# A change to a kernel

A Trainium2 kernel in raw Bass. Each change is traced through the code before it is run; then its result is given, and at the end why.

## The inputs

From the reference program:

~~~python
D_MODEL = 1024
BATCH = 1
SEQ = 512
DEPTH = 2
CHUNK = 64
EPS = 1e-6
D_FF = 2816
SSD_HEADS = 8
SSD_HEAD_DIM = 64
SSD_INNER = SSD_HEADS * SSD_HEAD_DIM
SSD_GROUPS = 2
SSD_STATE = 128
SSD_CONV = 4
SSD_XBC = SSD_INNER + 2 * SSD_GROUPS * SSD_STATE
SSD_HPG = SSD_HEADS // SSD_GROUPS
S5_WIDTH = 512
S5_GROUP = 16
S5_GROUPS = S5_WIDTH // S5_GROUP
S5_STATE = 64
ATT_HEADS = 8
ATT_HEAD_DIM = 64
ATT_WIDTH = ATT_HEADS * ATT_HEAD_DIM
LEFT_CHUNKS = 8
BAND_CHUNKS = LEFT_CHUNKS + 1
BAND = BAND_CHUNKS * CHUNK
MAX_REL = 128
POOL_WINDOWS = (2, 4, 8, 16)
POOL_GROUPS = len(POOL_WINDOWS)
POOL_WIDTH = 512
POOL_GROUP = POOL_WIDTH // POOL_GROUPS
POOL_MAX = max(POOL_WINDOWS)
EVEN_IN = SSD_INNER + SSD_XBC + SSD_HEADS + S5_WIDTH
EVEN_OUT = SSD_INNER + S5_WIDTH
ODD_IN = 3 * ATT_WIDTH + POOL_WIDTH
ODD_OUT = ATT_WIDTH + POOL_WIDTH
N_EVEN = (DEPTH + 1) // 2
N_ODD = DEPTH // 2
DEPTH_2 = 1
HEAD_DIM = 64
N_HEADS = 8
DILATED_GROUPS = ((128, 1), (512, 4), (2048, 16))
def setup_inputs(seed=0):
    out = dict(first_inputs(seed))
    for name, value in second_inputs(seed + 1).items():
        if name != "x":
            out[name + "_2"] = value
    return out
def setup_inputs(seed=0):
    import zlib
    import numpy as np
    out = dict(_drawn_inputs(seed))
    spreads = {}
    factors = {'ssd_conv_b': 2.951,
     'ssd_d': 6.791,
     's5_a_re': 64.0,
     's5_b_re': 2.771,
     's5_b_im': 2.811,
     's5_c_re': 2.834,
     's5_c_im': 2.799,
     's5_b_glu': 8.0,
     'attn_q_norm': 8.0,
     'attn_k_norm': 8.0,
     'attn_rel_bias': 8.0,
     'conv_b_2': 8.0,
     'conv_ln_g_2': 8.0,
     'conv_ln_b_2': 31.849,
     'ln1_b_2': 2.768,
     'ln2_b_2': 2.884}
    for name, (base, spread) in spreads.items():
        noise = np.random.default_rng([zlib.crc32(name.encode()), seed]).standard_normal(out[name].shape)
        drawn = base * np.exp(spread * noise) if base else spread * noise
        out[name] = jnp.asarray(drawn.astype(out[name].dtype))
    for name, factor in factors.items():
        out[name] = (out[name] * factor).astype(out[name].dtype)
    return out
~~~

## The kernel

This version passes the check below. Parts that the changes do not touch are left out, as marked.

~~~python
from contextlib import ExitStack, contextmanager
import numpy as np
import concourse.bass as bass
from concourse import mybir
F32 = mybir.dt.float32
F32R = mybir.dt.float32r
ALU = mybir.AluOpType
ACT = mybir.ActivationFunctionType
AX = mybir.AxisListType
P = 128
S = 512
D = 1024
# ... lines 13 to 31 left out
    def __init__(self, kc, src, x, k0, bank, start=True, stop=True):
        self.kc, self.src, self.x, self.k0 = kc, src, x, k0
        self.bank, self.start, self.stop = bank, start, stop
# ... lines 35 to 67 left out
class Core:
# ... lines 69 to 89 left out
        self.PS = ctx.enter_context(nc.psum_tensor("PS", [P, 8, 512], F32))
# ... lines 91 to 100 left out
    def sem(self, name):
        return (self.stage_sems or self.ctx).enter_context(self.nc.semaphore(self.tag(name)))
# ... lines 103 to 237 left out
        for _ in range(n):
# ... lines 239 to 345 left out
def feed(co, name, x=None):
# ... lines 347 to 353 left out
def copy_stage(co, st, reads, scaled=False, loads=()):
# ... lines 355 to 361 left out
        def _(sp):
            co.load(sp, st)
            if loads:
                sp.wait_ge(arrived, 16 * len(loads))
        @block.tensor
        def _(pe):
            if scale:
                scale.pe(pe)
            co.multiply(pe, st, bank_free)
        @block.gpsimd
        def _(pool):
            for to, src in loads:
                pool.dma_start(to, src).then_inc(arrived, 16)
        @block.scalar
        def _(act):
            act.sem_inc(bank_free, 4)
            def read(i, c):
                if reads and reads(i, c)[0] == "act":
                    co.wait_units(act, st, i, c)
                    reads(i, c)[1](one(co.PS, c)).then_inc(bank_free, 1)
            co.run(act, st, co.split_hi, read, (lambda: scale.act(act)) if scale else None)
        @block.vector
        def _(dve):
            def read(i, c):
                if reads and reads(i, c)[0] == "dve":
                    co.wait_units(dve, st, i, c)
                    reads(i, c)[1](one(co.PS, c)).then_inc(bank_free, 1)
            co.run(dve, st, co.split_lo, read, (lambda: scale.dve(dve)) if scale else None)
# ... lines 390 to 401 left out
    def __init__(self, co, ctx, st, banks, alpha, beta, gain, SQ=None, split=True):
        name = co.tag("res")
        self.co, self.st, self.banks, self.alpha, self.beta, self.gain, self.split = co, st, banks, alpha, beta, gain, split
# ... lines 405 to 409 left out
        co.summed_before = self.scale.summed if self.scale else None
# ... lines 411 to 420 left out
        co, v = self.co, self.co.nc.vector
# ... lines 422 to 432 left out
        co, v = self.co, self.co.nc.vector
# ... lines 434 to 441 left out
        co = self.co
# ... lines 443 to 452 left out
        co = self.co
# ... lines 454 to 468 left out
class NormedResidual:
# ... lines 470 to 474 left out
    def __init__(self, co, st, banks, alpha, beta, gain, bias, rows, parts=None, by_pool=()):
        assert beta == 1.0
        self.co, self.st, self.banks, self.alpha = co, st, banks, alpha
# ... lines 478 to 532 left out
    def pe_tail(self, pe):
        PS, X = self.co.PS, self.co.X
# ... lines 535 to 540 left out
        def turned(bank, tile):
# ... lines 542 to 562 left out
        for _ in range(n):
            self.co.nc.tensor.matmul(self.co.PS[:, self.IDLE, 0:P], self.co.ones[:], self.co.ones[:], start=True, stop=True)
    def begin_pair(self, pe, nxt):
        co = self.co
        both = DC - 3
# ... lines 568 to 570 left out
        co.begin_unit(pe, nxt, 0, range(both, DC), None, self.parted, first=False)
        co.begin_unit(pe, nxt, 1, range(both, DC), first=False)
# ... lines 573 to 577 left out
        co, v = self.co, self.co.nc.vector
# ... lines 579 to 618 left out
        co = self.co
# ... lines 620 to 650 left out
        co, k = self.co, self.bias + c
# ... lines 652 to 672 left out
        self.co.nc.scalar.activation(self.root, self.var, ACT.Sqrt, bias=self.co.cols[:, k:k + 1]).then_inc(self.rooted, 1)
# ... lines 674 to 681 left out
        self.co.nc.scalar.activation(x, x, ACT.Identity, bias=self.co.cols[:, k:k + 1]).then_inc(self.biased, 1)
# ... lines 683 to 685 left out
        self.co = co
        self.summed, self.rooted, self.ready = (co.sem(f"{name}_{s}") for s in ("summed", "rooted", "ready"))
    def pe(self, pe):
        co = self.co
        co.nc.tensor.matmul(co.PS[:, 7, :], co.ones[:], co.SS[:], start=True, stop=True).then_inc(self.summed, 1)
    def act(self, act):
        co, k = self.co, self.co.rms_eps
# ... lines 693 to 696 left out
        co = self.co
# ... lines 698 to 703 left out
def ffn(co, up, down, half, alpha, gain, normed=True, split=True, keep=None, cols=None, norm=None):
# ... lines 705 to 728 left out
        block = ctx.enter_context(co.block())
        @block.sync
        def _(sp):
            if tables:
                tables.load(sp)
            co.load(sp, up)
            co.load(sp, down)
            if norm:
                for c in range(DC):
                    sp.wait_ge(res.biased, c + 1)
                    sp.dma_start(co.dram["out"][c * P:(c + 1) * P, :], co.X[:, c, :]).then_inc(out_stored, 16)
                sp.wait_ge(out_stored, 16 * DC)
        @block.tensor
        def _(pe):
            if scale:
                scale.pe(pe)
            co.multiply(pe, up, banks_free, between=(lambda n: tables.pe(pe, n)) if tables else None)
            if norm:
                co.multiply(pe, down, res.bank_free, (g_ready, [HALF, FC] * 2),
                            between=lambda n: res.pe(pe, n // 2) if n % 2 else None)
                res.pe_tail(pe)
            else:
                co.multiply(pe, down, res.bank_free, (g_ready, [HALF, FC] * 2))
                res.begin_next(pe)
        @block.gpsimd
        def _(pool):
            if scale:
                pool.wait_ge(scale.summed, 1)
            if tables:
                tables.pool(pool)
            res.pool(pool)
            if keep is not None:
                for n in range(DC):
                    pool.wait_ge(res.bank_free, 2 + n + 1)
                    pool.dma_start(keep[:, n, :], co.X[:, n, :]).then_inc(kept, 16)
                pool.wait_ge(kept, 16 * DC)
# ... lines 765 to 830 left out
def add_stage(co, st, alpha, gain, split=True):
# ... lines 832 to 834 left out
        block = ctx.enter_context(co.block())
        @block.sync
        def _(sp):
            co.load(sp, st)
        @block.tensor
        def _(pe):
            co.multiply(pe, st, res.bank_free)
            res.begin_next(pe)
        @block.gpsimd
        def _(pool):
            res.pool(pool)
        @block.scalar
        def _(act):
            co.run(act, st, co.split_hi, lambda i, c: res.act(act, i, c), unrolled=True,
                   middle=(lambda: res.scale.act(act)) if res.scale else None, ahead=st.begun)
        @block.vector
        def _(dve):
            dve.sem_inc(res.bank_free, 4)
            co.run(dve, st, co.split_lo, lambda i, c: res.dve(dve, i, c), unrolled=True,
                   middle=(lambda: res.scale.dve(dve)) if res.scale else None, ahead=st.begun)
# ... lines 855 to 861 left out
        def _(sp):
            co.load(sp, st)
        @block.tensor
        def _(pe):
            co.multiply(pe, st, res.bank_free, between=lambda n: res.pe(pe, n))
            res.pe_tail(pe)
            res.begin_pair(pe, nxt)
        @block.gpsimd
        def _(pool):
            res.pool(pool)
            pool.wait_ge(co.lo_ready, nxt.base + 1)
            pool.wait_ge(co.hi_ready, nxt.base + 2)
            nc.gpsimd.tensor_sub(co.wl[1][:, 0:DC * P], co.raw[1][:, 0:DC * P],
                                 co.wh[1][:, 0:DC * P].bitcast(F32)).then_inc(co.lo_ready, 1)
            res.part_by_pool(pool)
        @block.scalar
        def _(act):
            for j in range(RAW):
                co.split_hi(act, st, 1, j)
                if j >= 2:
                    res.act(act, j + 2)
            co.split_hi(act, nxt, 0, 0)
            res.act(act, 6)
            res.act_table(act)
            res.act(act, 7)
            res.act_copy(act)
            co.split_hi(act, nxt, 0, 1)
            res.act_root(act)
            for c in range(DC):
                res.act_round(act, c)
                if c in res.POOLED:
                    res.add_bias(act, c, res.rounded)
            co.split_hi(act, nxt, 0, 2)
            for c in range(DC):
                if c not in res.POOLED:
                    res.add_bias(act, c, res.parted)
            co.split_hi(act, nxt, 0, 3)
# ... lines 899 to 939 left out
def enter(co, gain):
    nc, d = co.nc, co.dram
    st = co.stages[0]
    with ExitStack() as ctx:
# ... lines 944 to 948 left out
        co.summed_before = scale.summed
        block = ctx.enter_context(co.block())
        @block.sync
        def _(sp):
            sp.dma_start(co.cols[:], d["cols"]).then_inc(loaded, 16)
            co.load_unit(sp, st, 0, 0)
            for c in range(DC):
                sp.dma_start(co.X[:, c, :], d["xT"][c * P:(c + 1) * P, :]).then_inc(arrived[c], 16)
            for j in range(1, RAW):
                co.load_unit(sp, st, 0, j)
            sp.wait_ge(loaded, 16)
            for k, table in enumerate(co.mats):
                sp.dma_start(table[:], d["mats"][:, k * P:(k + 1) * P]).then_inc(loaded, 16)
            for j in range(RAW - 1):
                co.load_unit(sp, st, 1, j)
            sp.wait_ge(loaded, 16 + 16 * len(co.mats))
        @block.gpsimd
        def _(pool):
            nc.gpsimd.memset(co.ones[:], 1.0).then_inc(added, 1)
        @block.tensor
        def _(pe):
            pe.sem_inc(co.unit_done, SPLIT)
            def summed(pe):
                pe.wait_ge(added, DC)
                scale.pe(pe)
            co.begin_stage(pe, st, parted, lambda pe, bank: None, summed, 1)
        @block.scalar
        def _(act):
            def square(c):
                nc.scalar.activation(SQ[:, c], co.X[:, c], ACT.Square).then_inc(squared, 1)
            co.split_hi(act, st, 0, 0)
            act.wait_ge(loaded, 16)
            for c in range(DC):
                act.wait_ge(arrived[c], 16)
                nc.scalar.activation(co.Hh[:, c], co.X[:, c], ACT.Copy,
                                     scale=co.cols[:, gain + c:gain + c + 1]).then_inc(rounded, 1)
            co.split_hi(act, st, 0, 1)
            for c in range(4):
                square(c)
            co.split_hi(act, st, 0, 2)
            for c in range(4, DC):
                square(c)
            co.split_hi(act, st, 0, 3)
            scale.act(act)
        @block.vector
        def _(dve):
            v = nc.vector
            def add(c):
                dve.wait_ge(squared, c + 1)
                dve.wait_ge(added, c)
                v.tensor_add(co.SS[:], SQ[:, 0] if c == 1 else co.SS[:], SQ[:, c]).then_inc(added, 1)
            co.split_lo(dve, st, 0, 0)
            dve.wait_ge(loaded, 16)
            for c in range(DC):
                dve.wait_ge(arrived[c], 16)
                dve.wait_ge(rounded, c + 1)
                v.scalar_tensor_tensor(co.Hl[:, c], co.X[:, c], co.cols[:, gain + c:gain + c + 1],
                                       co.Hh[:, c].bitcast(F32), ALU.mult, ALU.subtract).then_inc(parted, 1)
            co.split_lo(dve, st, 0, 1)
            for c in range(1, 4):
                add(c)
            co.split_lo(dve, st, 0, 2)
            for c in range(4, DC):
                add(c)
            co.split_lo(dve, st, 0, 3)
            scale.dve(dve)
# ... lines 1015 to 1017 left out
class StepSizes:
    def __init__(self, co, ROW, C, AC, cols):
        self.co, self.ROW, self.AC, self.cols = co, ROW, AC, cols
        self.ready, self.turned, self.exped, self.pooled = (
            co.sem(f"dt_{s}") for s in ("ready", "turned", "exped", "pooled"))
        self.steps = 0
# ... lines 1024 to 1027 left out
    def step(self, dve, ins):
        self.steps += 1
        ins.then_inc(self.ready, 1)
        dve.wait_ge(self.ready, self.steps)
    def take(self, dve):
        co = self.co
        self.step(dve, co.nc.vector.tensor_mul(self.ROW, co.PS[0:SSD_H, DT_BANK, :], co.RS[0:SSD_H, :]))
    def turn(self, pe):
        co = self.co
# ... lines 1037 to 1040 left out
        m.then_inc(self.turned, 1)
    def begin(self, dve):
# ... lines 1043 to 1046 left out
        dve.wait_ge(self.turned, 1)
# ... lines 1048 to 1086 left out
        co, a = self.co, self.rows[6]
# ... lines 1088 to 1102 left out
def even_input(co, stages, U, U8, Z, XB, XC, ROW, SZ, AC, XDT, CB, TOE, cols, loads):
    nc = co.nc
    st_u, st_x, st_bc, st_z = stages
    (bank_free, u_taken, z_taken, z_active, taken, tapped0, tapped, activated, cols_done, cols_read, x_done,
     x_read, cb_done, diagonal, cb_read, cut_off) = (
        co.sem(f"ein_{s}") for s in ("bank_free", "u_taken", "z_taken", "z_active", "taken", "tapped0",
# ... lines 1109 to 1116 left out
    with co.block() as block:
        @block.sync
        def _(sp):
            for st in stages:
                co.load(sp, st)
# ... lines 1122 to 1162 left out
        def _(pool):
            d = co.dram["s5_u"]
            nc.gpsimd.memset(TOE[:, 0:BL - 1, :], 0.0).then_inc(toe_zeroed, 1)
            for c in range(4):
                pool.wait_ge(u_taken, c + 1)
                pool.dma_start(d[c * P:(c + 1) * P], U[:, c]).then_inc(u_stored, 16)
            pool.wait_ge(u_stored, 16 * 4)
            by_lag = d.rearrange("(g i) l b -> l i g b", i=16)
            for m in range(BL):
                pool.dma_start(U8[16 * m:16 * m + 16], by_lag[BL - 1 - m]).then_inc(u_in, 16)
            for to, src in loads:
                pool.dma_start(to, src).then_inc(arrived, 16)
            sizes.series(pool)
            pool.wait_ge(toe_zeroed, 1)
            for m in range(BL):
                pool.dma_start(TOE[16 * m:16 * m + 16, BL - 1 - m:BL, :], table[:, 0:m + 1, :]).then_inc(toe_in, 16)
            pool.wait_ge(u_in, 16 * BL)
            pool.wait_ge(arrived, 16 * len(loads))
            pool.wait_ge(toe_in, 16 * BL)
        @block.scalar
        def _(act):
# ... lines 1184 to 1194 left out
            def copy_products(g):
                for t in range(TT):
                    act.wait_ge(cb_done, g * TT + t + 1)
                    m = nc.scalar.activation(CB[:, g, t * P:(t + 1) * P], co.PS[:, CB_BANK[t], 0:P], ACT.Copy)
                    if t < TT - 1:
                        m.then_inc(diagonal, 1)
                        m = nc.scalar.activation(CB[:, g, OFF[t]:OFF[t] + S - (t + 1) * P],
                                                 co.PS[:, CB_BANK[t], P:S - t * P], ACT.Copy)
# ... lines 1203 to 1286 left out
class S5Tables:
    def __init__(self, co, EX, cols):
        self.co, self.cols = co, cols
# ... lines 1290 to 1302 left out
        (self.ready, self.acted, self.phased, self.folded, self.cosine, self.e_made, self.e_turned, self.e_evicted,
         self.f_made, self.k_evicted) = (co.sem(f"s5t_{s}") for s in (
# ... lines 1305 to 1307 left out
        self.steps = 0
    def step(self, dve, ins):
        self.steps += 1
        ins.then_inc(self.ready, 1)
        dve.wait_ge(self.ready, self.steps)
# ... lines 1313 to 1350 left out
    def act(self, act, n):
        a = self.co.nc.scalar
        ar, ai, dt, mag, ang, ph, sn, cs, _, t1, t2, den, fre, fim, phh, phl = self.rows
# ... lines 1354 to 1378 left out
        if 13 <= n <= 20:
# ... lines 1380 to 1383 left out
            a.activation(self.DV[k % 2], self.co.PS[:, 6, :], ACT.Copy).then_inc(self.e_evicted, 1)
            if k == 7:
                a.activation(self.KT, self.co.PS[:, 7, :], ACT.Copy).then_inc(self.k_evicted, 1)
# ... lines 1387 to 1533 left out
def states_and_heads(co, U, YL, GD, DRIVE, OUT, TOE, V, AC, XDT, CB, XC, Z, st, PARTS, M, cols):
    nc = co.nc
    d = co.dram
    with ExitStack() as ctx:
# ... lines 1538 to 1552 left out
        z_taken, z_active, cut_off = (co.sem(f"sh_{s}") for s in ("z_taken", "z_active", "cut_off"))
        arrived = [co.sem(f"sh_arrived{q}") for q in range(4)]
        OUT_BANK = (3, 3, 3, 0)
        (cleared, decayed, driven, copied, swapped, first, turned, scanned, swapped_back, backed, out_done,
         evicted, out_turned, squared, own, spread, seg_ready, lower, powered, weighted, y_done, skipped, gated, added, gelued) = (
            co.sem(f"sh_{s}") for s in (
                "cleared", "decayed", "driven", "copied", "swapped", "first", "turned", "scanned",
                "swapped_back", "backed", "out_done", "evicted", "out_turned", "squared", "own", "spread", "seg_ready", "lower", "powered", "weighted",
                "y_done", "skipped", "gated", "added", "gelued"))
        (summed, rooted, inverted, laid, g_rounded, g_parted, normed, rounded, parted, gates, y_gated) = (
            co.sem(f"fin_{s}") for s in ("summed", "rooted", "inverted", "laid", "g_rounded", "g_parted",
                                         "normed", "rounded", "parted", "gates", "y_gated"))
        restored = co.soft_sem("fin_restored")
        block = ctx.enter_context(co.block())
        @block.gpsimd
        def _(pool):
            nc.gpsimd.memset(DEC[:, :, :, 0:1], 0.0).then_inc(cleared, 1)
            nc.gpsimd.memset(SB[:, :, :, 0:1], 0.0).then_inc(cleared, 1)
            for c in range(3):
                pool.wait_ge(g_rounded, c + 1)
                nc.gpsimd.tensor_sub(PARTS[1][:, c, :], T5[:, c, :], PARTS[0][:, c, :].bitcast(F32)).then_inc(g_parted, 1)
            pool.wait_ge(co.unit_done, SPLIT + st.base + RAW)
            pool.dma_start(co.X[:], d["kept"]).then_inc(restored, 16)
            pool.wait_ge(restored, 16)
        @block.sync
        def _(sp):
            for q in range(4):
                sp.dma_start(OUT[:, 8 * q:8 * q + 8, :].rearrange("p g n -> p (g n)"),
                             d["s5_out"][:, 1024 * q:1024 * q + 1024]).then_inc(arrived[q], 16)
            for q in range(4):
                sp.wait_ge(arrived[q], 16)
            co.load(sp, st)
        @block.tensor
        def _(pe):
            mm = nc.tensor.matmul
            def drives(q):
                if q >= 2:
                    pe.wait_ge(copied, q - 1)
# ... lines 1591 to 1594 left out
            def swap_drives(q):
                pe.wait_ge(copied, q + 1)
# ... lines 1597 to 1599 left out
            def swap_states(q):
                pe.wait_ge(turned, q + 1)
                pe.wait_ge(scanned, q + 1)
                mm(co.PS[:, 2, :], co.swap, G[:, q % 2, :], start=True, stop=True).then_inc(swapped_back, 1)
            def outputs(q):
# ... lines 1605 to 1608 left out
                if q == 3:
                    pe.wait_ge(copied, 3)
# ... lines 1611 to 1637 left out
            def heads(c):
                pe.wait_ge(weighted, 2 * c + 2)
# ... lines 1640 to 1679 left out
            def lay_root(g):
                pe.wait_ge(inverted, 1)
# ... lines 1682 to 1726 left out
        def _(act):
            def decay(q):
# ... lines 1729 to 1733 left out
                nc.scalar.activation(DEC[:, q % 2, :, 1:NB], m, ACT.Copy).then_inc(decayed, 1)
            def copy(q):
# ... lines 1736 to 1740 left out
                nc.scalar.activation(DC_[q % 2][:], co.PS[:, q % 2, :], ACT.Copy).then_inc(copied, 1)
            def evict(q):
                act.wait_ge(out_done, q + 1)
                nc.scalar.activation(YB(q).rearrange("p (l j i) -> p j l i", l=BL, i=16),
                                     co.PS[:, OUT_BANK[q], :].rearrange("p (j l i) -> p j l i", l=BL, i=16),
                                     ACT.Copy).then_inc(evicted, 1)
# ... lines 1747 to 1750 left out
            def power(h):
# ... lines 1752 to 1764 left out
                nc.scalar.activation(SEG[:, h % 3, 0:S], SEG[:, h % 3, 0:S], ACT.Exp, scale=-1.0).then_inc(powered, 1)
# ... lines 1766 to 1782 left out
            def round_g(c):
                act.wait_ge(gelued, c + 1)
                act.wait_ge(backed, 4)
                nc.scalar.activation(PARTS[0][:, c, :], T5[:, c, :], ACT.Copy).then_inc(g_rounded, 1)
# ... lines 1787 to 1792 left out
            def norm_hi(c):
                act.wait_ge(normed, c + 1)
                nc.scalar.activation(M[0][:, c, :], XC[:, c, :], ACT.Copy).then_inc(rounded, 1)
# ... lines 1796 to 1800 left out
            def gated_hi(c):
                act.wait_ge(y_gated, c + 1)
                nc.scalar.activation(M[0][:, 4 + c, :], Z[:, c, :], ACT.Copy).then_inc(rounded, 1)
# ... lines 1804 to 1834 left out
        def _(dve):
# ... lines 1836 to 1841 left out
            def turn(q):
                dve.wait_ge(copied, q + 1)
                v.tensor_mul(T(q), co.PS[:, q % 2, :], CS(q)).then_inc(first, 1)
                dve.wait_ge(swapped, q + 1)
                v.tensor_mul(V, co.PS[:, 2, :], SN(q)).then_inc(turned, 1)
                dve.wait_ge(first, q + 1)
                dve.wait_ge(turned, q + 1)
# ... lines 1849 to 1866 left out
            def weigh(h):
                dve.wait_ge(powered, h + 1)
                if h == 4:
                    dve.wait_ge(cut_off, 1)
                v.tensor_mul(SEG[:, h % 3, :], SEG[:, h % 3, :], CB[:, h // 4, :]).then_inc(weighted, 1)
# ... lines 1872 to 1902 left out
            def invert():
                dve.wait_ge(rooted, 1)
                v.reciprocal(ROOTS[:, 1, :], ROOTS[:, 0, :]).then_inc(inverted, 1)
            def norm(c):
# ... lines 1907 to 1909 left out
                v.scalar_tensor_tensor(XC[:, c, :], XC[:, c, :], co.cols[:, k:k + 1], co.PS[:, ROOT_BANK[c // 2], :],
                                       ALU.mult, ALU.mult).then_inc(normed, 1)
# ... lines 1912 to 1947 left out
def to_buffer(co, buf, func=ACT.Copy):
    def reads(i, c):
        if c % 2 == 0 or func != ACT.Copy:
# ... lines 1951 to 1999 left out
class Windows:
    def __init__(self, co, UU, POOLED, PB, RC):
        self.co, self.UU, self.POOLED, self.PB, self.RC = co, UU, POOLED, PB, RC
        self.pooling = co.sem("pooling")
    def pool(self, pool, u_ready):
        g_ = self.co.nc.gpsimd
        steps = [0]
        def step(ins):
            steps[0] += 1
            ins.then_inc(self.pooling, 1)
            pool.wait_ge(self.pooling, steps[0])
# ... lines 2011 to 2023 left out
def odd_input(co, st, QK, V, UU, windows, cols, loads):
    nc = co.nc
    with ExitStack() as ctx:
# ... lines 2027 to 2030 left out
        bank_free, u_ready, spread, copied, taken, squared, summed, rooted, inverted, normed, stored = (
            co.sem(f"oi_{s}") for s in ("bank_free", "u_ready", "spread", "copied", "taken", "squared", "summed", "rooted",
                                        "inverted", "normed", "stored"))
        block = ctx.enter_context(co.block())
        @block.sync
        def _(sp):
            co.load(sp, st, further=False)
        @block.gpsimd
        def _(pool):
            pool.wait_ge(u_ready, 1)
            for to, src in loads:
                pool.dma_start(to, src).then_inc(arrived, 16)
            pool.wait_ge(arrived, 16 * len(loads))
            windows.pool(pool, u_ready)
        @block.tensor
        def _(pe):
            def total(n):
                if n == 3:
                    for t in range(TT):
                        m = nc.tensor.matmul(co.PS[:, 6, t:t + 1], co.RS[:, t * P:(t + 1) * P], co.ident[:, 0:1],
                                             start=True, stop=True)
                    m.then_inc(spread, 1)
                if 5 <= n <= 12:
                    k = n - 5
                    pe.wait_ge(squared, k + 1)
                    if k >= 2:
                        pe.wait_ge(rooted, k - 1)
                    nc.tensor.matmul(co.PS[:, 4 + k % 2, :], co.heads, SQ[:, k % 2, :], start=True,
                                     stop=True).then_inc(summed, 1)
            co.multiply(pe, st, bank_free, between=total)
            co.idle_products(7, 7)
        @block.scalar
        def _(act):
            act.sem_inc(bank_free, RAW)
            def root(k):
                act.wait_ge(summed, k + 1)
                if k >= 2:
                    act.wait_ge(normed, k - 1)
# ... lines 2069 to 2072 left out
            def read(i, c):
# ... lines 2074 to 2081 left out
                if i == 3 and c == 3:
                    co.wait_units(act, st, i, c)
                    act.wait_ge(copied, 1)
# ... lines 2085 to 2089 left out
        def _(dve):
            v = nc.vector
            def norm(k):
                dve.wait_ge(rooted, k + 1)
                v.reciprocal(R[:, k % 2, :], R[:, k % 2, :]).then_inc(inverted, 1)
                dve.wait_ge(inverted, k + 1)
                g = cols["q_gain"] if k < 4 else cols["k_gain"]
                v.scalar_tensor_tensor(QK[:, k, :], QK[:, k, :], co.cols[:, g:g + 1], R[:, k % 2, :],
                                       ALU.mult, ALU.mult).then_inc(normed, 1)
            def read(i, c):
# ... lines 2100 to 2104 left out
                if i == 1 and c == 0:
                    dve.wait_ge(spread, 1)
                    v.tensor_copy(RSC[:], co.PS[:, 6, 0:TT]).then_inc(copied, 1)
# ... lines 2108 to 2121 left out
def chunk_attend(co, QK, V, BIAS, M, POOLED, PW, cols, nxt):
    nc = co.nc
    order = [(0, 1, 2, 3)] + 3 * [(3, 1, 2, 0)]
    steps = [(c, t) for c in range(4) for t in order[c]]
    n = len(steps)
    with ExitStack() as ctx:
        SC = co.sb("ca_sc", [P, 3, 2, S], ctx=ctx)
        PT = co.sb("ca_pt", [P, 2, 2, S], ctx=ctx)
        ST = co.sb("ca_st", [P, 3, 4, 2], ctx=ctx)
        T = [co.RS, co.SS]
        (scored, biased, negated, powered, inverted, normed, turned, copied, weighted, out_hi, out_lo, pooled, scaled,
         rounded, parted) = (co.sem(f"ca_{s}") for s in (
            "scored", "biased", "negated", "powered", "inverted", "normed", "turned", "copied", "weighted", "out_hi",
            "out_lo", "pooled", "scaled", "rounded", "parted"))
        block = ctx.enter_context(co.block())
        width = lambda k: (steps[k][1] + 1) * P
        @block.sync
        def _(sp):
            co.load_second(sp, nxt)
        @block.tensor
        def _(pe):
            def scores(k):
                c, t = steps[k]
# ... lines 2145 to 2147 left out
                for s in range(2):
                    r = HD * s
                    nc.tensor.matmul(co.PS[:, 2 * (k % 2) + s, 0:w], QK[r:r + HD, c, t * P:(t + 1) * P],
                                     QK[r:r + HD, 4 + c, 0:w], start=True, stop=True).then_inc(scored, 1)
            def turn(k):
                for s in range(2):
                    pe.wait_ge(normed, 2 * k + s + 1)
                    if k >= 1:
                        pe.wait_ge(copied, 2 * (k - 1) + s + 1)
                    for j in range(steps[k][1] + 1):
                        m = nc.tensor.transpose(co.PS[:, 4 + s, j * P:(j + 1) * P], SC[:, k % 3, s, j * P:(j + 1) * P],
                                                co.ident)
                    m.then_inc(turned, 1)
            def weigh(k):
                c, t = steps[k]
                pe.wait_ge(copied, 2 * k + 2)
                if k % TT == 0 and c >= 2:
                    pe.wait_ge(out_lo, c - 1)
# ... lines 2166 to 2171 left out
                m.then_inc(weighted, 1)
# ... lines 2173 to 2183 left out
            for k in range(n + 3):
# ... lines 2185 to 2193 left out
                if k == n + 1:
                    pe.wait_ge(out_lo, 3)
# ... lines 2196 to 2200 left out
            pe.wait_ge(out_lo, 4)
# ... lines 2202 to 2205 left out
        def _(act):
            for k in range(n + 3):
                if 2 <= k < n + 2:
                    w = width(k - 2)
                    if k >= 4:
                        act.wait_ge(weighted, k - 3)
                    for s in range(2):
                        act.wait_ge(turned, 2 * (k - 2) + s + 1)
                        nc.scalar.activation(PT[:, k % 2, s, 0:w], co.PS[:, 4 + s, 0:w], ACT.Copy).then_inc(copied, 1)
                if k < n:
                    w = width(k)
                    act.wait_ge(negated, k + 1)
                    for s in range(2):
                        nc.scalar.activation(SC[:, k % 3, s, 0:w], SC[:, k % 3, s, 0:w], ACT.Exp,
                                             bias=ST[:, k % 3, 1, s:s + 1], accum_out=ST[:, k % 3, 2, s:s + 1]).then_inc(powered, 1)
                if k == SPLIT_STEP:
                    co.split_hi(act, nxt, 0, 1)
                if k >= n + 1:
                    for g in (2 * (k - n - 1), 2 * (k - n - 1) + 1):
                        act.wait_ge(scaled, g + 1)
                        nc.scalar.activation(M[0][:, 4 + g, :], T[g % 2][:], ACT.Copy).then_inc(rounded, 1)
                if k >= 3 and (k - 3) % TT == TT - 1:
                    c = steps[k - 3][0]
                    act.wait_ge(weighted, k - 2)
                    nc.scalar.activation(M[0][:, c, :], co.PS[:, 6 + c % 2, :], ACT.Copy).then_inc(out_hi, 1)
# ... lines 2231 to 2233 left out
        def _(dve):
            v = nc.vector
            for k in range(n + 3):
                if k < n:
                    c, t = steps[k]
                    w = width(k)
                    if k >= 3:
                        dve.wait_ge(turned, 2 * (k - 3) + 2)
                    for s in range(2):
                        dve.wait_ge(scored, 2 * k + s + 1)
                        v.tensor_tensor_reduce(SC[:, k % 3, s, 0:w], co.PS[:, 2 * (k % 2) + s, 0:w],
                                               BIAS[:, 2 * c + s, S - w:S], op0=ALU.add, op1=ALU.max, scale=1.0,
                                               scalar=NEG, accum_out=ST[:, k % 3, 0, s:s + 1]).then_inc(biased, 1)
                    dve.wait_ge(biased, 2 * k + 2)
                    v.tensor_scalar(ST[:, k % 3, 1, :], ST[:, k % 3, 0, :], -1.0, None, ALU.mult).then_inc(negated, 1)
                if 1 <= k < n + 1:
                    b = (k - 1) % 3
                    dve.wait_ge(powered, 2 * k)
                    v.reciprocal(ST[:, b, 3, :], ST[:, b, 2, :]).then_inc(inverted, 1)
                    dve.wait_ge(inverted, k)
                    w = width(k - 1)
                    for s in range(2):
                        v.tensor_scalar(SC[:, b, s, 0:w], SC[:, b, s, 0:w], ST[:, b, 3, s:s + 1], None,
                                        ALU.mult).then_inc(normed, 1)
# ... lines 2258 to 2270 left out
                if k >= 4 and (k - 4) % TT == TT - 1 or k == n + 2:
                    c = steps[min(k - 4, n - 1)][0] if k < n + 2 else 3
                    dve.wait_ge(out_hi, c + 1)
                    v.tensor_sub(M[1][:, c, :], co.PS[:, 6 + c % 2, :], M[0][:, c, :].bitcast(F32)).then_inc(out_lo, 1)
            for j in range(SPLIT, RAW):
                co.split_lo(dve, nxt, 0, j)
@stage
def window_attend(co, QKV, MASK, PTA, PTB, OH, OL, scale, nxt):
    nc = co.nc
    steps = [(c, r) for c in range(4) for r in range(4)]
    n = len(steps)
# ... lines 2282 to 2296 stand in the diff
            def scores(k):
                c, r = steps[k]
                if k >= 2:
                    pe.wait_ge(masked, 2 * (k - 2) + 2)
                for j in range(TT):
                    first = P * max(j - 1, 0)
                    for s in range(2):
                        p = HD * s
                        mm(co.PS[32 * j:32 * j + 32, 2 * (k % 2) + s, 0:2 * P],
                           QKV[p:p + HD, c, j * P + r:(j + 1) * P:4], QKV[p:p + HD, 4 + c, first:first + 2 * P],
                           start=True, stop=True)
                for g in (1, 2):
                    for s in range(2):
                        p = HD * s
                        m = mm(co.PS[:, 2 * (k % 2) + s, (1 + g) * P:(2 + g) * P], QKV[p:p + HD, 8 * g + c, r * P:(r + 1) * P],
                               QKV[p:p + HD, 8 * g + 4 + c, r * P:(r + 1) * P], start=True, stop=True)
                        if g == 2:
# ... lines 2314 to 2329 stand in the diff
                    for s in range(2):
                        h = 2 * c + s
                        m = mm(co.PS[HD * s:HD * s + HD, 6 + c % 2, r * P:(r + 1) * P],
                               QKV[:, 24 + 4 * g + r, h * HD:(h + 1) * HD], PTB[k % 2][:, s, (g - 1) * P:g * P],
                               start=g == 1 and r == 0, stop=False)
                if r == 3:
                    for j in range(TT):
                        for b in range(2 if j else 1):
                            for s in range(2):
                                h = 2 * c + s
                                at = PTA[c % 2][:, 2 * s + b, :].rearrange("p (r q) -> p r q", r=4)
                                m = mm(out_of(c)[HD * s:HD * s + HD, :, 32 * j:32 * j + 32],
                                       QKV[:, 24 + max(j - 1, 0) + b, h * HD:(h + 1) * HD], at[:, :, 32 * j:32 * j + 32],
                                       start=False, stop=j == TT - 1 and b == 1)
                m.then_inc(weighted, 1)
            def score_read(pe, bank):
                pe.wait_ge(masked, 2 * (n - 2 + bank // 2) + bank % 2 + 1)
# ... lines 2347 to 2352 left out
                    co.begin_unit(pe, nxt, 0, range(0, 4), score_read, last=False)
                if k == n + 1:
                    co.begin_unit(pe, nxt, 0, range(4, 8), first=False)
                if k >= 3:
                    weigh(k - 3)
            for j in range(1, RAW - 1):
                co.begin_unit(pe, nxt, j, range(8), score_read)
        @block.scalar
        def _(act):
            for k in range(n + 3):
                if 2 <= k < n + 2:
                    c, r = steps[k - 2]
                    if k >= 4:
                        act.wait_ge(weighted, k - 3)
                    for s in range(2):
                        act.wait_ge(turned, 2 * (k - 2) + s + 1)
                        if r == 0 and c >= 2 and s == 0:
                            act.wait_ge(weighted, 4 * (c - 1))
# ... lines 2371 to 2377 stand in the diff
                        nc.scalar.activation(SC[:, k % 3, s, :], SC[:, k % 3, s, :], ACT.Exp, scale=scale,
                                             bias=ST[:, k % 3, 1, s:s + 1], accum_out=ST[:, k % 3, 2, s:s + 1]).then_inc(powered, 1)
                if k == SPLIT_STEP:
                    co.split_hi(act, nxt, 0, 1)
                if k >= 3 and steps[k - 3][1] == 3:
                    c = steps[k - 3][0]
                    act.wait_ge(weighted, k - 2)
                    nc.scalar.activation(back(OH, c), out_of(c), ACT.Copy).then_inc(out_hi, 1)
            for j in range(SPLIT, RAW):
                co.split_hi(act, nxt, 0, j)
        @block.vector
        def _(dve):
            v = nc.vector
            for k in range(n + 3):
                if k < n:
                    c, r = steps[k]
                    if k >= 3:
                        dve.wait_ge(turned, 2 * (k - 3) + 2)
                    for s in range(2):
                        dve.wait_ge(scored, 2 * k + s + 1)
                        v.tensor_tensor_reduce(SC[:, k % 3, s, :].rearrange("p (a b) -> p a b", a=2),
                                               co.PS[:, 2 * (k % 2) + s, :].rearrange("p (a b) -> p a b", a=2), mask(MASK, r),
                                               op0=ALU.add, op1=ALU.max, scale=1.0, scalar=NEG,
                                               accum_out=ST[:, k % 3, 0, s:s + 1]).then_inc(masked, 1)
                    dve.wait_ge(masked, 2 * k + 2)
                    v.tensor_scalar(ST[:, k % 3, 1, :], ST[:, k % 3, 0, :], -scale, None, ALU.mult).then_inc(negated, 1)
                if 1 <= k < n + 1:
                    b = (k - 1) % 3
# ... lines 2406 to 2413 stand in the diff
                    c = steps[k - 4][0] if k < n + 2 else 3
                    dve.wait_ge(out_hi, c + 1)
                    v.tensor_sub(back(OL, c), out_of(c), back(OH, c).bitcast(F32)).then_inc(out_lo, 1)
            for j in range(SPLIT, RAW):
                co.split_lo(dve, nxt, 0, j)
def plan_odd(co):
    st = feed(co, "oin")
    st.tokens = {3: (lambda t: slice(t * P, (t + 1) * P), 0, 0)}
    return st, feed(co, "oout")
def odd_mixer(co, plan, cols, gain):
    nc = co.nc
    st_in, st_out = plan
# ... lines 2426 to 2455 left out
        self.co, self.U, self.CV, self.cols = co, U, CV, cols
# ... lines 2457 to 2472 left out
def hybrid_input(co, st, QKV, U, A, B, CV, conv, loads):
    nc = co.nc
    with ExitStack() as ctx:
        ROPE = co.sb("ROPE", [P, 2, S], ctx=ctx)
        arrived = co.soft_sem("rope_arrived")
        zeroed, bank_free, opened, gated, taken, cosines, sines, done, tapped = (
            co.sem(f"rope_{s}") for s in ("zeroed", "bank_free", "opened", "gated", "taken", "cosines", "sines", "done",
                                          "tapped"))
        swapped = [co.sem(f"rope_swapped{c}") for c in range(RAW)]
        cos, sin = (ROPE[:, k:k + 1, :] for k in range(2))
        first_qk, first_v = 2, 8
        block = ctx.enter_context(co.block())
        @block.gpsimd
        def _(pool):
            nc.gpsimd.memset(U[:, :, 0:TAPS - 1], 0.0).then_inc(zeroed, 1)
            pool.dma_start(ROPE[:], co.dram["rope"].rearrange("p (a s) -> p a s", s=S)).then_inc(arrived, 16)
            for to, src in loads:
                pool.dma_start(to, src).then_inc(arrived, 16)
        @block.sync
        def _(sp):
            co.load(sp, st, further=False)
        @block.tensor
        def _(pe):
            co.multiply(pe, st, bank_free, between=lambda n: None)
            pe.wait_ge(bank_free, RAW * st.bodies)
            co.idle_products(0, 6)
        @block.scalar
        def _(act):
# ... lines 2501 to 2508 left out
            def read(i, c):
# ... lines 2510 to 2514 left out
                elif first_qk <= i < first_v:
# ... lines 2516 to 2521 left out
                    nc.scalar.activation(one(QKV, n), one(co.PS, c), ACT.Copy).then_inc(taken, 1)
# ... lines 2523 to 2526 left out
                elif i >= first_v and c == RAW - 1:
                    co.wait_units(act, st, i, c)
                    for t in range(2 if i == st.bodies - 1 else TT):
                        nc.scalar.activation(QKV[:, 24 + RAW * (i - first_v) + t, :], co.PS[:, st.tokens[i][1] + t, :],
                                             ACT.Copy).then_inc(bank_free, 1)
# ... lines 2532 to 2583 left out
def gates_and_norm(co, st, GT, CV, CH, CL, cols):
    nc = co.nc
    gain, bias, width = cols["conv2_g"], cols["conv2_lb"], 4 * P
    with ExitStack() as ctx:
# ... lines 2588 to 2590 left out
        (bank_free, summed, meaned, centered, squared, scaled, rooted, normed, biased, rounded, parted) = (
            co.sem(f"gn_{s}") for s in ("bank_free", "summed", "meaned", "centered", "squared", "scaled", "rooted",
                                        "normed", "biased", "rounded", "parted"))
        block = ctx.enter_context(co.block())
        @block.sync
        def _(sp):
            co.load(sp, st)
        @block.tensor
        def _(pe):
            def total(j):
                if j == RAW:
                    for c in range(4):
                        pe.wait_ge(squared, c + 1)
                        m = nc.tensor.matmul(co.PS[:, 5, :], co.ones[:], SQ[:, c, :], start=c == 0, stop=c == 3)
                    m.then_inc(summed, 1)
            def bank_read(pe, bank):
                pe.wait_ge(bank_free, RAW * st.bodies + bank + 1)
                if bank == 1:
                    pe.wait_ge(parted, 4)
            for c in range(4):
                m = nc.tensor.matmul(co.PS[:, 4, :], co.ones[:], CV[:, c, :], start=c == 0, stop=c == 3)
            m.then_inc(summed, 1)
            co.multiply(pe, st, bank_free, between=total)
            co.begin_next(pe, st, None, bank_read, None)
        @block.scalar
        def _(act):
            act.sem_inc(bank_free, 4)
            def read(i, c):
# ... lines 2619 to 2630 left out
                if n in (8, 9):
                    for k in (2 * n - 16, 2 * n - 15):
                        act.wait_ge(normed, k + 1)
                        nc.scalar.activation(CV[:, k, :], CV[:, k, :], ACT.Silu,
                                             bias=co.cols[:, bias + k:bias + k + 1]).then_inc(biased, 1)
                if n in (10, 11):
                    for k in (2 * n - 20, 2 * n - 19):
                        act.wait_ge(biased, k + 1)
                        nc.scalar.activation(CH[:, k, :], CV[:, k, :], ACT.Copy).then_inc(rounded, 1)
            co.run(act, st, co.split_hi, read, unrolled=True, ahead=True)
        @block.vector
        def _(dve):
            v = nc.vector
            def read(i, c):
# ... lines 2645 to 2654 left out
                if n == 7:
                    dve.wait_ge(scaled, 1)
                    dve.wait_ge(centered, 4)
                    for k in range(4):
                        v.scalar_tensor_tensor(CV[:, k, :], CV[:, k, :], co.cols[:, gain + k:gain + k + 1], root,
                                               ALU.mult, ALU.mult).then_inc(normed, 1)
# ... lines 2661 to 2666 left out
def merge(co, st, GT, M, nxt, restored):
    nc = co.nc
    with ExitStack() as ctx:
        A = co.sb("merge_a", [P, 2, 1, S], ctx=ctx)
        B = co.sb("merge_b", [P, 2, 1, S], ctx=ctx)
        banks_free, first, added, rounded, done = (
            co.sem(f"merge_{s}") for s in ("banks_free", "first", "added", "rounded", "done"))
        block = ctx.enter_context(co.block())
        @block.sync
        def _(sp):
            co.load(sp, st, further=False)
            sp.dma_start(co.X[:], co.dram["kept"]).then_inc(restored, 16)
            co.load_second(sp, nxt)
            sp.wait_ge(restored, 16)
        @block.tensor
        def _(pe):
            def bank_read(pe, bank):
                pe.wait_ge(banks_free, DC + bank // 2 + 1)
            co.multiply(pe, st, banks_free)
            co.begin_next(pe, st, done, bank_read, None)
        @block.scalar
        def _(act):
            def read(i, c):
                act.wait_ge(added, 2 * i + c + 1)
                nc.scalar.activation(one(M[0], 2 * i + c), A[:, c], ACT.Copy).then_inc(rounded, 1)
            co.run(act, st, co.split_hi, read)
        @block.vector
        def _(dve):
            dve.sem_inc(banks_free, 2)
            def read(i, c):
                co.wait_units(dve, st, i, c)
                nc.vector.tensor_mul(A[:, c], one(co.PS, 2 * c), one(GT, 2 * i + c)).then_inc(first, 1)
                nc.vector.tensor_mul(B[:, c], one(co.PS, 2 * c + 1), one(GT, 8 + 2 * i + c)).then_inc(banks_free, 1)
                dve.wait_ge(banks_free, 2 + 2 * i + c + 1)
                nc.vector.tensor_add(A[:, c], A[:, c], B[:, c]).then_inc(added, 1)
                dve.wait_ge(rounded, 2 * i + c + 1)
                nc.vector.tensor_sub(one(M[1], 2 * i + c), A[:, c], one(M[0], 2 * i + c).bitcast(F32)).then_inc(done, 1)
            co.run(dve, st, co.split_lo, read)
def hybrid_mixer(co, st, cols):
    nc = co.nc
    CV = co.X[:, 0:4, :]
    with ExitStack() as ctx:
# ... lines 2709 to 2730 left out
        restored = co.sem("x_restored")
# ... lines 2732 to 2736 left out
def main(co, cols):
    co.eps, co.rms_eps = cols["ln_eps"], cols["eps"]
# ... lines 2739 to 2760 left out
    ffn(co, *last, 1.0, ALPHA, None, normed=False, norm=(cols["ln2_g"], cols["ln2_b"]))
# ... lines 2762 to 2792 left out
    for n, (f, _, l) in enumerate(ffns):
# ... lines 2794 to 2882 left out
~~~

## The check

Each version is built for the chip and then run in the instruction-level simulator with its race detector on. The run must end, and the outputs must be finite and agree with the reference within bounds. A version can fail by a data race, a semaphore race, a deadlock, NaN or inf, wrong values, a read of memory that it has not written, or a refusal by the build. The simulator fills memory that was never written with NaN and refuses most reads of bytes that still belong to an earlier tile.

## Change 1, to the kernel above

~~~diff
--- before.py
+++ after.py
@@ -2282,15 +2282,22 @@
     with ExitStack() as ctx:
         SC = co.sb("wa_sc", [P, 3, 2, S], ctx=ctx)
         ST = co.sb("wa_st", [P, 3, 4, 2], ctx=ctx)
-        scored, masked, negated, powered, inverted, normed, turned, copied, weighted, out_hi, out_lo = (
-            co.sem(f"wa_{s}") for s in ("scored", "masked", "negated", "powered", "inverted", "normed", "turned", "copied",
+        scored, masked, negated, powered, inverted, turned, copied, copied_v, weighted, out_hi, out_lo = (
+            co.sem(f"wa_{s}") for s in ("scored", "masked", "negated", "powered", "inverted", "turned", "copied", "copied_v",
                                         "weighted", "out_hi", "out_lo"))
+        normed = [co.sem(f"wa_normed{s}") for s in range(2)]
         block = ctx.enter_context(co.block())
         back = lambda t, c: t[:, c, :].rearrange("p (q r) -> p r q", r=4)
         out_of = lambda c: co.PS[:, 6 + c % 2, :].rearrange("p (r q) -> p r q", r=4)
         @block.sync
         def _(sp):
             co.load_second(sp, nxt)
+        @block.gpsimd
+        def _(pool):
+            for k in range(n):
+                b = k % 3
+                pool.wait_ge(inverted, k + 1)
+                nc.gpsimd.tensor_scalar(SC[:, b, 1, :], SC[:, b, 1, :], ST[:, b, 3, 1:2], None, ALU.mult).then_inc(normed[1], 1)
         @block.tensor
         def _(pe):
             mm = nc.tensor.matmul
@@ -2314,16 +2321,19 @@
                             m.then_inc(scored, 1)
             def turn(k):
                 for s in range(2):
-                    pe.wait_ge(normed, 2 * k + s + 1)
+                    pe.wait_ge(normed[s], k + 1)
                     if k >= 1:
-                        pe.wait_ge(copied, 4 * (k - 1) + 2 * s + 2)
+                        pe.wait_ge(copied, 3 * (k - 1) + s + 2)
+                        if s == 1:
+                            pe.wait_ge(copied_v, k)
                     for b in range(4):
                         m = nc.tensor.transpose(co.PS[:, 4 + s, b * P:(b + 1) * P], SC[:, k % 3, s, b * P:(b + 1) * P],
                                                 co.ident)
                     m.then_inc(turned, 1)
             def weigh(k):
                 c, r = steps[k]
-                pe.wait_ge(copied, 4 * k + 4)
+                pe.wait_ge(copied, 3 * k + 3)
+                pe.wait_ge(copied_v, k + 1)
                 if r == 0 and c >= 2:
                     pe.wait_ge(out_lo, c - 1)
                 for g in (1, 2):
@@ -2371,7 +2381,8 @@
                         nc.scalar.activation(PTA[c % 2][:, 2 * s:2 * s + 2, r * P:(r + 1) * P],
                                              co.PS[:, 4 + s, 0:2 * P].rearrange("p (b q) -> p b q", b=2),
                                              ACT.Copy).then_inc(copied, 1)
-                        nc.scalar.activation(PTB[k % 2][:, s, :], co.PS[:, 4 + s, 2 * P:4 * P], ACT.Copy).then_inc(copied, 1)
+                        if s == 0:
+                            nc.scalar.activation(PTB[k % 2][:, s, :], co.PS[:, 4 + s, 2 * P:4 * P], ACT.Copy).then_inc(copied, 1)
                 if k < n:
                     act.wait_ge(negated, k + 1)
                     for s in range(2):
@@ -2406,8 +2417,12 @@
                     dve.wait_ge(powered, 2 * k)
                     v.reciprocal(ST[:, b, 3, :], ST[:, b, 2, :]).then_inc(inverted, 1)
                     dve.wait_ge(inverted, k)
-                    for s in range(2):
-                        v.tensor_scalar(SC[:, b, s, :], SC[:, b, s, :], ST[:, b, 3, s:s + 1], None, ALU.mult).then_inc(normed, 1)
+                    v.tensor_scalar(SC[:, b, 0, :], SC[:, b, 0, :], ST[:, b, 3, 0:1], None, ALU.mult).then_inc(normed[0], 1)
+                if 2 <= k < n + 2:
+                    if k >= 4:
+                        dve.wait_ge(weighted, k - 3)
+                    dve.wait_ge(turned, 2 * (k - 2) + 2)
+                    v.tensor_copy(PTB[k % 2][:, 1, :], co.PS[:, 5, 2 * P:4 * P]).then_inc(copied_v, 1)
                 if k == SPLIT_STEP + 1:
                     co.split_lo(dve, nxt, 0, 1)
                 if k >= 4 and steps[k - 4][1] == 3 or k == n + 2:
~~~

### Trace

1. The diff, hunk by hunk.
 - Names: `normed` becomes a list of two semaphores, and `copied_v` is new.
 - New GpSimd body: for each k it waits on `inverted` and scales `SC[:, b, 1, :]` by `ST[:, b, 3, 1:2]`.
 - PE `turn`: waits on `normed[s]`, on `copied` counted in threes, and for s=1 on `copied_v`.
 - PE `weigh`: waits on `copied` 3k+3 and `copied_v` k+1.
 - ScalarE: the `PTB` copy stays for s=0 only, reading bank 4. The `PTA` copies stay for both halves (banks 4 and 5).
 - VectorE: scales only half 0. It gains waits on `weighted` and `turned`, and a `tensor_copy` from `co.PS[:, 5, 2*P:4*P]` into `PTB[k % 2][:, 1, :]`.

2. Does GpSimd read finished data? At k=0 it waits `inverted` >= 1. That increment sits on `v.reciprocal(ST[:, b, 3, :], ST[:, b, 2, :])`, which writes both columns, after `dve.wait_ge(powered, 2 * k)` with VectorE's k=1, so both Exp instructions of step 0 are done. At the last step, k=15, it waits for 16, and VectorE supplies 16 over k=1..16. Both operands are in SBUF, so the ban on GpSimd touching PSUM is respected. The new body holds no earlier Pool instruction whose output crosses cores, since each trip reads and writes the same partitions in place.

3. Can slot b be refilled while GpSimd still works? For step 3, VectorE waits `turned` 2 before rewriting `SC` slot 0. The second `turned` increment follows `pe.wait_ge(normed[1], 1)`, which GpSimd posts on completion of step 0. The reciprocal that rewrites `ST[:, 0, 3, :]` for step 3 comes later still. The multiply by VectorE in half 0 and the one by GpSimd in half 1 touch disjoint bytes. Slot reuse is therefore ordered.

4. Counts of `copied`. ScalarE gives, per step, `PTA` s=0, `PTB` s=0, `PTA` s=1: values 1, 2, 3 at step 0 and 4, 5, 6 at step 1.
 `turn(1)`, s=0 waits 3·0+0+2 = 2: both bank 4 reads of step 0. For s=1 it waits 3, the bank 5 `PTA` read, plus `copied_v` 1, the bank 5 `PTB` read.
 `weigh(0)` waits 3 and 1; `weigh(15)` waits 48 and 16. ScalarE supplies 48 in all, and VectorE's `2 <= k < n + 2` gives 16. The arithmetic fits.

5. Is the old `PTB` still being read when VectorE writes it? At k=4 VectorE writes `PTB[0]` for step 2 after `weighted` >= 1, so `weigh(0)`, the previous reader of `PTB[0]`, is complete. At k=17 it waits 14, covering step 13, the last reader of that parity. The half s=0 on ScalarE retains the same wait in the unchanged lines. A VectorE copy with 4-byte input from PSUM into SBUF is legal.

6. Can the new VectorE waits close a cycle? At k VectorE waits on `turned` for step k-2, which needs `normed[0]` for k-2, posted in VectorE's trip k-1, and `copied_v` k-2, posted in trip k-1 as well. It also waits on `weighted` k-3, meaning `weigh(k-4)`, whose `copied_v` is from trip k-2. All lie in earlier trips. ScalarE's copies at trip k need step k-2 turned and `weighted` k-3; its Exp for step k needs `negated` k+1, posted before VectorE's new waits in the same trip. The PE lines that place `scores` and `turn` are left out, so their exact order is unseen; nothing printed forms a loop.

7. Who reads bank 5 once `turn` has filled it? Take step 0, at k=2 on both engines.
 - ScalarE, s=1: `act.wait_ge(turned, 2)`, then `PTA` reads `co.PS[:, 4 + s, 0:2 * P]`, which is bank 5, columns 0-255, all 128 partitions.
 - VectorE: `dve.wait_ge(turned, 2)`, then `tensor_copy` reads bank 5, columns 256-511, all 128 partitions.
 Does a line order the two reads? VectorE's other new wait is `weighted`, absent before k=4, and afterwards it concerns step k-4. It never waits on `copied`. ScalarE waits on `turned` and, in places, `weighted`, but not on `copied_v` before its `PTA` read. `turned` >= 2 releases both at once. Before the change both reads were on ScalarE's queue, so bank 5 had one reading engine.

8. Does read against read matter? The columns are disjoint, but the 2 KiB bank is the same. The Trainium skill's page on PSUM says two engines on one bank and quadrant at once raise `PSUM_COLLISION`, ScalarE reads against VectorE reads included, even at disjoint columns, and that readers then mostly get wrong data. The kernel's own style agrees: in `states_and_heads`, VectorE's `turn` has `dve.wait_ge(copied, q + 1)` before reading `co.PS[:, q % 2, :]`, the bank that ScalarE's `copy` reads, though its first product needs only the bank's contents.

9. Do later trips separate the reads by chance? At a middle trip, k=8, ScalarE does two bank 4 copies and then the bank 5 copy, while VectorE does two reductions, the negating `tensor_scalar`, a reciprocal and a multiply before its own. Those delays are timing, with no semaphore between the two reads. At the last, k=17, VectorE has no reductions left and both can be waiting for `turned` 32 together. All 16 steps carry the same unordered pair.

10. Remaining places. `score_read` uses `masked`, whose increments are untouched. `PTA`'s guard on `weighted` is unchanged. Banks 6 and 7 keep the `out_hi`/`out_lo` chain.

11. Weighing. Semaphore counts, slot reuse and progress hold on the printed lines. The fault is the pair of bank 5 reads by ScalarE and VectorE, first met at step 0. The doubt is whether the race detector counts two reads of one bank as a conflict; as the hardware treats them as one, the likely result is a reported PSUM bank conflict.

Verdict before the run: it fails with a data race (chance of passing: 23 in 100).

### Result

The version failed with a data race.

~~~text
PsumBankConflict: PSUM bank conflict (core 0): Activation READ(PS) and the earlier DVE READ(PS) both use PSUM bank 5, partitions 0-31, and nothing orders them: the earlier instruction is DVE instruction #1432 and engine Activation is only synchronized with DVE instructions through #1424.
Prior Instruction I-12851 : DVE TensorCopy wait:S[wa_turned_244]>=2 out=[dt.float32@RS_set+256:[[512, 128], [1, 256]]] in=[dt.float32@PS_set+2816:[[4096, 128], [1, 256]]]  update:S[wa_copied_v_246]++1
Current Instruction I-12671 : ACT Activation wait:S[wa_turned_244]>=2 out=[dt.float32@X_set+3072:[[4096, 128], [512, 2], [1, 128]]] in=[dt.float32@PS_set+2560:[[4096, 128], [1, 256]], 0, 1, 0] func=ActivationFunctionType.Copy  update:S[wa_copied_245]++1
~~~

## Trying a fix

Step 7 found it. The message pairs ScalarE's `PTA` copy (element 2560, columns 0-255) with VectorE's `tensor_copy` (2816, columns 256-511) in bank 5; both wait only `wa_turned` 2. VectorE must wait for the last of each step's three `copied` increments.

~~~diff
--- before.py
+++ after.py
@@ -2423,4 +2423,5 @@
                         dve.wait_ge(weighted, k - 3)
                     dve.wait_ge(turned, 2 * (k - 2) + 2)
+                    dve.wait_ge(copied, 3 * (k - 2) + 3)
                     v.tensor_copy(PTB[k % 2][:, 1, :], co.PS[:, 5, 2 * P:4 * P]).then_inc(copied_v, 1)
                 if k == SPLIT_STEP + 1:
~~~

The waits run from 3 at step 0 to 48 at step 15, matching ScalarE's supply, and each covers that step's bank 5 read. The next ScalarE read of bank 5 follows `turn`, which waits on `copied_v`. ScalarE's copies in trip k need nothing that VectorE posts after this wait, so no cycle appears on the printed lines. The remaining risk is a conflict with the left-out PE order or another fault hidden behind this one. Chance of passing: 88 in 100.

The patched version passed the check.

The pass confirms that ordering VectorE's bank 5 read after ScalarE's removes the conflict, and that the added wait closes no cycle; the patched version was not run on a chip. The patch cures the fault and keeps the whole change. Its price is that VectorE's queue is held at that copy until ScalarE's three copies of the same step are done. "VectorE must wait" is too strong: `act.wait_ge(copied_v, k - 1)` before ScalarE's s=1 `PTA` copy would also order the pair, though no run tested it.

## Why change 1 failed

The rule, stated by the message and by the Trainium skill's PSUM page: two unordered accesses by different engines to one bank and 32-partition quadrant conflict, even two reads of disjoint columns. Before the change, ScalarE's in-order queue held both reads.

A chip would be harmed whenever the two reads overlap in time: with streams made to overlap, that page measured the error for this pairing on 20 of 20 executes.

The trace in hindsight. Step 7 decided it, and step 8 supplied the read-against-read rule. The recounts hold: `copied` 3 per step and 48 in all, `copied_v` 16, `turned` 32 at the last step. The result settles the doubt in step 11 "whether the race detector counts two reads of one bank as a conflict": it does. Step 6 left open where PE calls `scores` and `turn`. The failing run stops at the conflict and could not settle that, but the patched version keeps every wait of the change, adds one, and runs to the end, so those waits close no cycle.

To carry over. When part of a PSUM bank's evacuation moves to another engine, check that any two accesses to that bank and quadrant by different engines, reads and writes alike, are ordered; disjoint columns and read-only access do not make them safe.
